# A change to a kernel

A Trainium2 kernel in Tile. Each change is traced through the code before it is run; then its result is given, and at the end why.

## The inputs

From the reference program:

~~~python
D_MODEL = 2048
BATCH = 1
SEQ = 256
DEPTH = 2
DEC_BATCH = 8
DEC_SEQ = 8
PAST_LEN = 1024
PAGE_SIZE = 128
EPS = 1e-6
NEG = -1e30
N_EVEN = (DEPTH + 1) // 2
N_ODD = DEPTH // 2
D_CONV = D_MODEL // 2
CONV_W = 31
HEAD_DIM = 128
DIL_GROUPS = ((128, 1), (512, 4), (2048, 16))
N_DGROUPS = len(DIL_GROUPS)
HEADS_PER_GROUP = 4
D_ATT = N_DGROUPS * HEADS_PER_GROUP * HEAD_DIM
D_ATT_OUT = HEADS_PER_GROUP * HEAD_DIM
CHUNK = 128
D_GATE = D_MODEL
N_SG = 8
D_SG = D_GATE // N_SG
N_MEM = 256
MEM_HEADS = 4
MEM_HEAD_DIM = 128
D_MEMATT = MEM_HEADS * MEM_HEAD_DIM
D_FF = 4 * D_MODEL
kernel_name = 'hybrid_conv_dilated_gmlp_decoder_step'
~~~

The reference program's inputs, by name, type and shape:

~~~text
x_prompt: float32 [1, 256, 2048]
x_sample: float32 [8, 8, 2048]
mem_prompt: float32 [1, 256, 2048]
state_conv: float32 [1, 8, 30, 1024]
cache_k_w128: float32 [1, 8, 128, 4, 128]
cache_v_w128: float32 [1, 8, 128, 4, 128]
cache_k_w512: float32 [1, 8, 512, 4, 128]
cache_v_w512: float32 [1, 8, 512, 4, 128]
cache_k_w2048: float32 [1, 8, 1024, 4, 128]
cache_v_w2048: float32 [1, 8, 1024, 4, 128]
cache_mem_k: float32 [2, 8, 256, 4, 128]
cache_mem_v: float32 [2, 8, 256, 4, 128]
g_mix: float32 [2, 2048]
w_in_e: float32 [1, 2048, 6656]
conv_w: float32 [1, 31, 1024]
conv_b: float32 [1, 1024]
conv_ln_g: float32 [1, 1024]
conv_ln_b: float32 [1, 1024]
q_norm_e: float32 [1, 3, 128]
k_norm_e: float32 [1, 3, 128]
w_out_e: float32 [1, 1536, 2048]
w_in_o: float32 [1, 2048, 4096]
b_in_o: float32 [1, 4096]
v_ln_g: float32 [1, 2048]
v_ln_b: float32 [1, 2048]
w_s: float32 [1, 8, 128, 128]
b_s: float32 [1, 8, 128]
w_out_o: float32 [1, 2048, 2048]
g_xmem: float32 [2, 2048]
g_mem: float32 [2, 2048]
wq_mem: float32 [2, 2048, 512]
wk_mem: float32 [2, 2048, 512]
wv_mem: float32 [2, 2048, 512]
q_norm_mem: float32 [2, 128]
k_norm_mem: float32 [2, 128]
wo_mem: float32 [2, 512, 2048]
g_ffn: float32 [2, 2048]
w_ffn1: float32 [2, 2048, 8192]
w_ffn2: float32 [2, 8192, 2048]
~~~

## The kernel

This version passes the check below. Parts that the changes do not touch are left out, as marked.

~~~python
import concourse.bass as bass
from concourse import bass_isa, mybir
F32 = mybir.dt.float32
F32R = mybir.dt.float32r
BF16 = mybir.dt.bfloat16
AF = mybir.ActivationFunctionType
ALU = mybir.AluOpType
AX = mybir.AxisListType
PSUM = bass.MemoryType.PSUM
P = 128
T = 320
TP = 256
D = 2048
EPS = 1e-6
NEG = -1e30
QS = 128 ** -0.5
A_ORDER = ("C0 Q0 Q1 C1 Q2 C2 Q3 Q4 C3 Q5 C4 Q6 Q7 C5 Q8 C6 R0 C7 R1 R2 R3 R4 R5 R6 R7 R8").split()
def a_cols(name):
    n = int(name[1:])
    if name[0] == "C":
        return [n * P, 1024 + n * P]
    kind, g = divmod(n, 3)
    h0 = 0 if name[0] == "Q" else 2
    return [2048 + kind * 1536 + (g * 4 + h0 + e) * P for e in range(2)]
def stream_order():
    out = []
    def memkv(l, part):
        for k in range(0, 16, 2):
            out.append((part, l, [k, k + 1], None))
    def gemm(name, l, ks, cols):
        for i in range(0, len(ks), 4):
            out.append((name, l, ks[i:i + 4], cols))
    def pairs(name, l, ks, n, off=0):
        for p in range(n):
            gemm(name, l, ks, [off + 2 * p * P, off + (2 * p + 1) * P])
# ... lines 36 to 59 left out
CC = {}
def _cc():
    n = 0
    for nm, w in (("g_mix0", 16), ("g_mix1", 16), ("g_xmem0", 16), ("g_xmem1", 16), ("g_mem0", 16), ("g_mem1", 16),
                  ("g_ffn0", 16), ("g_ffn1", 16), ("conv_w", 8 * 31), ("conv_b", 8), ("ln_g", 8), ("ln_b", 8),
                  ("qn", 3), ("kn", 3), ("b_in", 32), ("vln_g", 16), ("vln_b", 16), ("qnm", 2), ("knm", 2),
                  ("ident", 128)):
        CC[nm] = (n, n + w)
        n += w
    return n
NG = 128
NCC = _cc()
SC = 128 + 512 + 512
SW = SC + 96
MW = SW + 384 + 768
def program(nc, tc, i, o):
    import itertools
    from contextlib import ExitStack
    uid = itertools.count()
    order = stream_order()
    NH = len(order)
    mm = nc.tensor.matmul
    act = nc.scalar.activation
    V = nc.vector
    es = ExitStack()
    base = es.enter_context(tc.tile_pool(name="base", bufs=1))
    wpool = es.enter_context(tc.tile_pool(name="wpool", bufs=3))
    pg = es.enter_context(tc.tile_pool(name="pg", bufs=2, space=PSUM))
    es.enter_context(tc.manual_schedule())
    def mk(pool, shape, tag, dt=F32, bufs=None):
        kw = {} if bufs is None else {"bufs": bufs}
        return pool.tile(list(shape), dt, tag=tag, name=f"{tag}_{next(uid)}", **kw)
    def bc(ap, n):
        return ap.unsqueeze(1).to_broadcast([ap.shape[0], n, ap.shape[-1]])
    RAW, LOOK = 4, 3
    st = {"dma": 0, "split": 0, "use": 0, "look": LOOK}
    raws, split = {}, {}
    def dma_to(n):
        while st["dma"] <= min(n, NH - 1):
            t = mk(wpool, [P, 1024], "raw", bufs=RAW)
            nc.sync.dma_start(out=t, in_=i["wall"][st["dma"]])
            raws[st["dma"]] = t
            st["dma"] += 1
    def split_to(n):
        while st["split"] <= min(n, NH - 1):
            h = st["split"]
            dma_to(h + RAW - 1)
            src = raws.pop(h)
            hi = mk(wpool, [P, 1024], "whi", F32R, LOOK + 1)
            lo = mk(wpool, [P, 1024], "wlo", F32R, LOOK + 1)
            nc.scalar.copy(out=hi, in_=src)
            V.tensor_sub(out=lo, in0=src, in1=hi.bitcast(F32))
            split[h] = (hi, lo)
            st["split"] += 1
    def take():
        n = st["use"]
        split_to(n + st["look"])
        split.pop(n - 1, None)
        st["use"] += 1
        return split[n]
    lanes = {}
    often = {"att", "prm", "pr", "sa", "x", "new"}
    def lane(name, gen):
        lanes.setdefault(name, []).append(gen)
    def step(name):
        q = lanes.get(name)
        while q:
            try:
                next(q[0])
                return True
            except StopIteration:
                q.pop(0)
        return False
    def mini():
        for name in list(lanes):
            if name in often:
                step(name)
    def pump():
        for name in ("evac", "conv", "evac", "conv"):
            step(name)
        for name in list(lanes):
            if name not in ("evac", "conv"):
                step(name)
    def pause(n):
        for _ in range(n):
            yield
    def drain(*names):
        n = 0
        while any(lanes.get(k) for k in names or list(lanes)):
            pump()
            n += 1
            assert n < 5000, {k: len(v) for k, v in lanes.items()}
    posts = []
    def flush():
        while posts:
            posts.pop(0)()
    def products(ps, acts, ks, nk):
# ... lines 157 to 159 left out
        for e, k in enumerate(ks):
# ... lines 161 to 167 left out
            if e == 1:
                mini()
    def gemm(acts, evac, nk=None, after=None):
        nk = nk or 2 * len(acts[0])
        ps = mk(pg, [P, 2, 512], "g")
        for k in range(0, nk, 4):
            products(ps, acts, range(k, k + 4), nk)
            if k + 4 == nk:
                evac(ps)
            if after:
                after(k // 4)
            pump()
    gain, cst = mk(base, [P, NG], "gain"), mk(base, [P, NCC - NG], "cst")
    ones = mk(base, [P, P], "ones")
    small = mk(base, [P, 3], "eps")
    epst = small[:, :1]
    nc.gpsimd.memset(ones, 1.0)
    nc.gpsimd.memset(epst, EPS)
    def cc(name, j=0):
        c = CC[name][0] + j
        return gain[:, c:c + 1] if c < NG else cst[:, c - NG:c - NG + 1]
    ident = cst[:, CC["ident"][0] - NG:]
    def across(dst, src):
        nc.gpsimd.partition_all_reduce(dst, src, P, bass_isa.ReduceOp.add)
    def newton(ps, n, s, a, beside=None, root=True):
        if root:
            act(out=s, in_=ps, func=AF.Abs_reciprocal_sqrt, bias=epst, scale=1.0 / n)
        act(out=a, in_=s, func=AF.Square)
        if beside:
            beside()
        V.scalar_tensor_tensor(out=a, in0=ps, scalar=n * EPS, in1=a, op0=ALU.add, op1=ALU.mult)
        V.tensor_scalar(out=a, in0=a, scalar1=-0.5 / n, scalar2=1.5, op0=ALU.mult, op1=ALU.add)
    def slot(pool, name, n):
        return ([mk(pool, [P, 2, T], f"{name}h{p}", F32R, 1) for p in range(n)],
                [mk(pool, [P, 2, T], f"{name}l{p}", F32R, 1) for p in range(n)])
    def split2(src, hi, lo):
        nc.scalar.copy(out=hi, in_=src)
        V.tensor_sub(out=lo, in0=src, in1=hi.bitcast(F32))
    def gsplit(src, g, hi, lo):
        act(out=hi, in_=src, func=AF.Copy, scale=g)
        V.scalar_tensor_tensor(out=lo, in0=src, scalar=g, in1=hi.bitcast(F32), op0=ALU.mult, op1=ALU.subtract)
    rcol = small[:, 1:3]
    mrow = []
    def memstat(new):
        piece = {}
        def load(q):
            if q < 8:
                piece[q] = new("mraw", [P, 2, TP], F32)
                nc.sync.dma_start(out=piece[q], in_=i["mem"][q])
        load(0)
        load(1)
        acc = new("macc", [P, 2, TP], F32)
        yield
        for q in range(8):
            yield
            sq = piece[q] if q else acc
            act(out=sq, in_=piece[q], func=AF.Square)
            if q:
                V.tensor_add(out=acc, in0=acc, in1=sq)
            load(q + 2)
        V.tensor_add(out=acc[:, 0, :], in0=acc[:, 0, :], in1=acc[:, 1, :])
        yield
        ps = mk(pa, [P, 512], "a")
        mm(out=ps[:, :TP], lhsT=ones, rhs=acc[:, 0, :], start=True, stop=True)
        s, r = new("mrs", [P, TP], F32), new("mr", [P, TP], F32)
        newton(ps[:, :TP], D, s, r)
        V.tensor_mul(out=r, in0=r, in1=s)
        mrow.append(r)
        t = acc.rearrange("p a (b c) -> p (a b) c", c=P)[:, :2, :]
        V.tensor_mul(out=t, in0=r.rearrange("p (b c) -> p b c", c=P), in1=bc(ident, 2))
        V.tensor_reduce(out=rcol, in_=t, axis=AX.X, op=ALU.add)
    def memkv(l, part, new, follow=None, deep=3):
        piece, hl = {}, {}
        def load(q):
            if q < 8:
                piece[q] = new("mraw", [P, 2, TP], F32)
                nc.sync.dma_start(out=piece[q], in_=i["mem"][q])
            elif follow and q == 8:
                follow[0]()
        def prep(k):
            q, e = divmod(k, 2)
            hl[k] = new("mhl", [P, 2, TP], F32R)
            gsplit(piece[q][:, e, :], cc(f"g_mem{l}", k), hl[k][:, 0, :], hl[k][:, 1, :])
            if e == 1:
                load(q + deep)
        def start():
            for q in range(deep):
                load(q)
        def ahead(n=4):
            while len(hl) < min(n, 16):
                prep(len(hl))
            if follow and n > 16:
                follow[1](n - 16)
        def body():
            g = mk(pg, [P, 2, 512], "g")
            for k in range(16):
                ahead(k + 5)
                if k % 2 == 0:
                    wh, wl = take()
                    flush()
                mh, ml = hl[k][:, 0, :], hl[k][:, 1, :]
                o0 = (k % 2) * 512
                if part == "K":
                    for h in range(4):
                        out = g[:, h // 2, (h % 2) * TP:(h % 2) * TP + TP]
                        w1, w2 = wh[:, o0 + h * P:o0 + h * P + P], wl[:, o0 + h * P:o0 + h * P + P]
                        mm(out=out, lhsT=w1, rhs=mh, start=(k == 0 and h % 2 == 0), stop=False, skip_group_check=True)
                        mm(out=out, lhsT=w1, rhs=ml, start=False, stop=False, skip_group_check=True)
                        mm(out=out, lhsT=w2, rhs=mh, start=False, stop=(k == 15 and h % 2 == 1), skip_group_check=True)
                else:
                    w1, w2 = wh[:, o0:o0 + 512], wl[:, o0:o0 + 512]
                    for c in range(2):
                        out = g[:, c, :]
                        m1, m2 = mh[:, c * P:c * P + P], ml[:, c * P:c * P + P]
                        mm(out=out, lhsT=m1, rhs=w1, start=(k == 0), stop=False)
                        mm(out=out, lhsT=m1, rhs=w2, start=False, stop=False)
                        mm(out=out, lhsT=m2, rhs=w1, start=False, stop=(k == 15))
                if k % 2:
                    pump()
                else:
                    mini()
            zs = []
            def scaled():
                for p in range(2):
                    z = new(f"mz{p}", [P, 2, TP], F32)
                    V.tensor_mul(out=z, in0=g[:, p, :].rearrange("p (a b) -> p a b", a=2), in1=bc(mrow[0], 2))
                    zs.append(z)
            if part == "K":
                scaled()
            if part == "V":
                for c in range(2):
                    vt = new(f"mv{c}", [P, 512], F32)
                    act(out=vt, in_=g[:, c, :], func=AF.Copy, scale=rcol[:, c:c + 1])
                    nc.gpsimd.dma_start(out=o["memv"][l, :, c, :], in_=vt)
            def finish():
                for p, z in enumerate(zs):
                    zf = z.rearrange("p a b -> p (a b)")
                    sq = new("mf0", [P, 512], F32)
                    act(out=sq, in_=zf, func=AF.Square)
                    yield
                    ps = mk(pa, [P, 512], "a")
                    mm(out=ps, lhsT=ones, rhs=sq, start=True, stop=True)
                    s, a = new("mf1", [P, 512], F32), new("mf2", [P, 512], F32)
                    newton(ps, P, s, a, lambda: V.scalar_tensor_tensor(
                        out=zf, in0=zf, scalar=cc("knm", l), in1=s, op0=ALU.mult, op1=ALU.mult))
                    out = new(f"mk{p}", [P, 512], F32) if l == 0 else zf
                    V.tensor_mul(out=out, in0=zf, in1=a)
                    nc.gpsimd.dma_start(out=o["memk"][l, p], in_=out)
            if part == "K":
                lane("fin", finish())
        return start, ahead, body
    X = slot(base, "X", 8)
    mb = mk(base, [P, MW], "mask", BF16)
    with tc.tile_pool(name="even", bufs=1) as ep, tc.tile_pool(name="pe", bufs=4, space=PSUM) as pa:
        KVR = 4
        act(out=mk(ep, [P, 1], "smx"), in_=epst, func=AF.Copy)
        nc.sync.dma_start(out=gain, in_=i["gain"])
        xt = [mk(ep, [P, 2, T], "kv", bufs=KVR) for _ in range(4)] + [mk(ep, [P, 2, T], f"y{c}") for c in (2, 3)] + \
             [mk(ep, [P, 2, T], "cbuf", bufs=2) for _ in range(2)]
        for p in range(8):
            nc.sync.dma_start(out=xt[p], in_=i["x"][:, 2 * p:2 * p + 2, :])
            if p % 2:
                dma_to(p // 2)
        nc.sync.dma_start(out=cst, in_=i["cst"])
        mst = []
        rr = []
        def prep_x(n):
            for p in (2 * n, 2 * n + 1):
                for e in range(2):
                    act(out=X[0][p][:, e, :], in_=xt[p][:, e, :], func=AF.Copy, scale=cc("g_mix0", 2 * p + e))
                for e in range(2):
                    V.scalar_tensor_tensor(out=X[1][p][:, e, :], in0=xt[p][:, e, :], scalar=cc("g_mix0", 2 * p + e),
                                           in1=X[0][p][:, e, :].bitcast(F32), op0=ALU.mult, op1=ALU.subtract)
        def sums():
            acc = mk(ep, [P, 2, T], "esq")
            for p in range(8):
                if p == 0:
                    act(out=acc, in_=xt[p], func=AF.Square)
                else:
                    sq = mk(ep, [P, 2, T], ("es", "ea")[p % 2])
                    act(out=sq, in_=xt[p], func=AF.Square)
                    V.tensor_add(out=acc, in0=acc, in1=sq)
                if p % 2:
                    yield
            load_conv(0)
            load_conv(1)
            kv_to(3)
            yield
            ps = mk(pa, [P, 512], "a")
            for e in range(2):
                mm(out=ps[:, :T], lhsT=ones, rhs=acc[:, e, :], start=(e == 0), stop=(e == 1))
            s, r = mk(ep, [P, T], "ea"), mk(ep, [P, T], "rr")
            newton(ps[:, :T], D, s, r)
            V.tensor_mul(out=r, in0=r, in1=s)
            rr.append(r)
            for e, (nm, f) in enumerate((("qn", -QS), ("kn", -1.0))):
                V.tensor_scalar_mul(gneg[:, 3 * e:3 * e + 3], cst[:, CC[nm][0] - NG:CC[nm][1] - NG], f)
        def masks():
            while not rr:
                yield
            mst.extend([mk(ep, [P, SW], "S"), mk(ep, [P, MW - SW], "Sp")])
            nc.sync.dma_start(out=mst[0], in_=i["mask"][:, :SW])
            nc.sync.dma_start(out=mst[1], in_=i["mask"][:, SW:])
            yield from pause(6)
            nc.scalar.copy(out=mb[:, :SW], in_=mst[0])
            yield
            nc.scalar.copy(out=mb[:, SW:], in_=mst[1])
        lane("masks", masks())
        ready = set()
        qk = {}
        vtok = {}
        vnew = {}
        ytile, mixo = {}, {}
        qpad = [mk(ep, [P, 4, 160], f"qpad{g}") for g in range(2)]
        ppad = [mk(ep, [P, 4, 160], f"ppad{c}") for c in range(2)]
        for t in qpad + ppad:
            nc.gpsimd.memset(t, 0.0)
        def diag(t):
            return t.rearrange("p s (j c) -> p s j c", c=40)[:, :, :, 0:8]
        cbuf = {}
        stage, moved = mk(ep, [P, 288], "stage"), []
        nc.gpsimd.memset(stage, 0.0)
        def load_conv(c):
            if c < 8:
                cbuf[c] = mk(ep, [P, 40, 38], "cbuf", bufs=2)
                nc.sync.dma_start(out=cbuf[c][:, 32:, :], in_=i["conv"][c].rearrange("p (b c) -> p b c", c=38))
        def evac_conv(c):
            def f(ps):
                while c not in cbuf or len(moved) < c:
                    step("conv")
                buf = cbuf[c]
                z = mk(ep, [P, 2, T], "ev")
                V.tensor_mul(out=z, in0=ps[:, :, :T], in1=bc(rr[0], 2))
                act(out=z[:, 1, :], in_=z[:, 1, :], func=AF.Sigmoid)
                V.tensor_mul(out=stage[:, 30:286], in0=z[:, 0, :TP], in1=z[:, 1, :TP])
                V.tensor_mul(out=buf[:, 32:, 30:], in0=z[:, 0, TP:].rearrange("p (b c) -> p b c", c=8),
                             in1=z[:, 1, TP:].rearrange("p (b c) -> p b c", c=8))
                nc.gpsimd.dma_start(out=o["conv_s"][c], in_=buf[:, 32:, :].rearrange("p b c -> p (b c)"))
                nc.gpsimd.dma_start(out=o["conv_p"][c], in_=stage[:, 256:286])
                lane("conv", conv(c, buf))
            return f
        ysum = mk(ep, [P, 2, T], "ysum")
        def conv(c, buf):
# ... lines 411 to 415 left out
            for q in range(5):
                n = min(8, 38 - 8 * q)
                nc.scalar.copy(out=buf[:, :32, 8 * q:8 * q + n], in_=stage[:, 8 * q:8 * q + TP].rearrange("p (b c) -> p b c", c=8)[:, :, :n])
            moved.append(c)
            y1 = mk(ep, [P, T], "odd").rearrange("p (b c) -> p b c", c=8)
# ... lines 421 to 431 left out
            if c == 1:
                nc.gpsimd.tensor_copy(out=ysum, in_=ytile[0])
            elif c % 2:
                V.tensor_add(out=ysum, in0=ysum, in1=ytile[c // 2])
            if c == 7:
                yield from conv_ln()
        def conv_ln():
            yield from pause(4)
            ps = mk(pa, [P, 512], "a")
            for e in range(2):
                mm(out=ps[:, :T], lhsT=ones, rhs=ysum[:, e, :], start=(e == 0), stop=(e == 1))
            mean = mk(ep, [P, T], "odd")
            nc.scalar.mul(out=mean, in_=ps[:, :T], mul=1.0 / 1024)
            sq = {}
            for p in range(5):
                if p < 4:
                    V.tensor_sub(out=ytile[p], in0=ytile[p], in1=bc(mean, 2))
                    sq[p] = mk(ep, [P, 2, T], "cbuf", bufs=2) if p else ysum
                    act(out=sq[p], in_=ytile[p], func=AF.Square)
                if p > 1:
                    V.tensor_add(out=ysum, in0=ysum, in1=sq[p - 1])
                yield
            yield from pause(4)
            ps = mk(pa, [P, 512], "a")
            for e in range(2):
                mm(out=ps[:, :T], lhsT=ones, rhs=ysum[:, e, :], start=(e == 0), stop=(e == 1))
            s, r = mk(ep, [P, T], "cbuf", bufs=2), mk(ep, [P, T], "odd")
            newton(ps[:, :T], 1024, s, r)
            V.tensor_mul(out=r, in0=r, in1=s)
            yield
# ... lines 462 to 467 left out
        def evac_head(pr, kind, g):
            def f(ps):
                z = mk(ep, [P, 2, T], f"qk{kind}{g}" if kind < 2 else "ev")
                V.tensor_mul(out=z, in0=ps[:, :, :T], in1=bc(rr[0], 2))
                if kind < 2:
                    sq = mk(ep, [P, 2, T], "esq")
                    n = mk(ep, [P, 2, T], "es")
                    act(out=sq, in_=z, func=AF.Square)
                    across(n, sq)
                    lane("evac", norm(z, n, pr, kind, g))
                else:
                    vs = z
                    nc.gpsimd.dma_start(out=o["kv"][pr, kind - 1, g], in_=vs)
                    lane("evac", values(vs, pr, g))
            return f
        def norm(dst, n, pr, kind, g):
            yield from pause(4)
            s, a = mk(ep, [P, 2, T], "esq"), mk(ep, [P, 2, T], "ea")
            act(out=s, in_=n, func=AF.Abs_reciprocal_sqrt, bias=epst, scale=1.0 / P)
            yield
            act(out=a, in_=s, func=AF.Square, scale=(0.5 / P) ** 0.5)
            V.scalar_tensor_tensor(out=a, in0=n, scalar=P * EPS, in1=a, op0=ALU.add, op1=ALU.mult)
            V.scalar_tensor_tensor(out=a, in0=a, scalar=1.5, in1=s, op0=ALU.subtract, op1=ALU.mult)
            V.scalar_tensor_tensor(out=dst, in0=dst, scalar=gneg[:, 3 * kind + g:3 * kind + g + 1], in1=a, op0=ALU.mult, op1=ALU.mult)
            if kind == 1:
                nc.gpsimd.dma_start(out=o["kv"][pr, 0, g], in_=dst)
            qk[pr, kind, g] = dst
            ready.add((pr, kind, g))
            yield
        vcat = {}
        def values(vs, pr, g):
            yield
            yield
            if g == 0:
                vcat[pr] = mk(ep, [P, 4, 96], "vcat")
            nc.gpsimd.tensor_copy(out=vcat[pr].rearrange("p (h b) c -> p h b c", h=2)[:, :, :, 32 * g:32 * g + 32],
                                  in_=vs[:, :, TP:].rearrange("p h (b c) -> p h b c", c=32))
            n = mk(pa, [P, 512], "a")
            for e in range(4):
                nc.tensor.transpose(n[:, e * P:e * P + P], vs[:, e // 2, (e % 2) * P:(e % 2) * P + P], ident)
            vt = mk(ep, [P, 4, P], f"vtok{g}")
            nc.scalar.copy(out=vt.rearrange("p a b -> p (a b)"), in_=n)
            vtok[pr, g] = vt
            if g == 2:
                yield
                yield
                n = mk(pa, [P, 512], "a")
                for s in range(4):
                    nc.tensor.transpose(n[:96, s * P:s * P + P], vcat[pr][:, s, :], ident)
                vn = mk(ep, [P, 4, P], "vnew")
                nc.scalar.copy(out=vn[:96].rearrange("p a b -> p (a b)"), in_=n[:96])
                vnew[pr] = vn
            ready.add((pr, 2, g))
# ... lines 521 to 523 left out
        def kv_to(n):
            while kvn[0] <= min(n, 71):
                t = mk(ep, [P, 1024], "kv", bufs=KVR)
                nc.sync.dma_start(out=t, in_=i["kv"][kvn[0]])
                kvt[kvn[0]] = t
                kvn[0] += 1
        AHEAD = 5
        def wait(*keys):
            while not all(k in ready for k in keys):
                yield
        def mix(pr, h, t, src):
            if pr == 0:
                if 0 not in mixo:
                    mixo[0] = mk(ep, [P, 2, T], "mixo")
                nc.scalar.copy(out=mixo[0][:, h, t], in_=src)
            else:
                split2(src, M[0][5][:, h, t], M[1][5][:, h, t])
        def attention(pr):
            S = mk(ep, [P, SW], "S")
            yield from wait((pr, 0, 0))
            def place(g):
                for h in range(2):
                    src = qk[pr, 0, g][:, h, TP:].rearrange("p (s j c) -> p s j c", j=4, c=8)
                    nc.gpsimd.tensor_copy(out=diag(qpad[g % 2])[:, 2 * h:2 * h + 2], in_=src)
# ... lines 548 to 579 left out
            mx, sm, pw = mk(ep, [P, 2], "smx"), mk(ep, [P, 2], "ssm"), S[:, :P]
            V.tensor_reduce(out=mx[:, 0:1], in_=S[:, :SC], axis=AX.X, op=ALU.max, negate=True)
            act(out=S[:, :SC], in_=S[:, :SC], func=AF.Exp, bias=mx[:, 0:1], accum_out=sm[:, 0:1])
            yield from pause(5)
            po = mk(pa, [P, 512], "a")
            def weights(c):
                ps = mk(pa, [P, 512], "a")
                n = min(2, 9 - c)
                for e in range(n):
                    nc.tensor.transpose(ps[:, e * P:e * P + P], S[:, (c + e) * P:(c + e) * P + P], ident)
                for e in range(n):
                    nc.scalar.copy(out=diag(ppad[(c + e) % 2]), in_=ps[:, e * P:e * P + P].rearrange("p (s j c) -> p s j c", j=4, c=8))
            weights(0)
            lane("new", attention_new(pr, S, mx, sm))
            yield from pause(3)
            for c in range(9):
# ... lines 596 to 609 left out
            yield
            yield from wait((pr, "new"), *[(pr, 2, g) for g in range(3)])
            act(out=oc, in_=po[:, :P], func=AF.Copy, scale=mx[:, 0:1])
            yield
            ps = mk(pa, [P, 512], "a")
            for s in range(4):
                mm(out=ps[32 * s:32 * s + 32, :P], lhsT=pw[:96, 32 * s:32 * s + 32], rhs=vnew[pr][:96, s, :], start=True, stop=True)
            V.scalar_tensor_tensor(out=oc, in0=ps[:, :P], scalar=mx[:, 1:2], in1=oc, op0=ALU.mult, op1=ALU.add)
            yield
            yield
            ps = mk(pa, [P, 512], "a")
            nc.tensor.transpose(ps[:, :P], oc, ident)
            mix(pr, slice(0, 2), slice(TP, T), ps[:, :P].rearrange("p (h t) -> p h t", h=2))
        def attention_new(pr, S, mx, sm):
            yield from wait(*[(pr, 1, g) for g in range(3)])
            yield from pause(4)
            ps = mk(pa, [P, 512], "a")
            for g in range(3):
                for s in range(4):
                    h, c = s // 2, TP + 32 * (s % 2)
                    mm(out=ps[32 * s:32 * s + 32, 32 * g:32 * g + 32], lhsT=qk[pr, 0, g][:, h, c:c + 32],
                       rhs=qk[pr, 1, g][:, h, c:c + 32], start=True, stop=True)
            new, nm, rs = S[:, SC:], mk(ep, [P, 1], "snm"), mk(ep, [P, 1], "srs")
            V.tensor_add(out=new, in0=ps[:, :96], in1=mb[:, SC:SW])
            V.tensor_reduce(out=mx[:, 1:2], in_=new, axis=AX.X, op=ALU.max, negate=True)
            act(out=new, in_=new, func=AF.Exp, bias=mx[:, 1:2], accum_out=sm[:, 1:2])
            V.tensor_reduce(out=nm, in_=mx, axis=AX.X, op=ALU.min)
            act(out=mx, in_=mx, func=AF.Exp, bias=nm, scale=-1.0)
# ... lines 638 to 641 left out
            yield from pause(4)
            ps = mk(pa, [P, 512], "a")
            nc.tensor.transpose(ps[:96, :P], new, ident)
            nc.scalar.copy(out=S[:96, :P], in_=ps[:96, :P])
            ready.add((pr, "new"))
            yield
        def prompt(pr):
            yield from wait(*[(pr, e, g) for e in range(2) for g in range(3)])
            pts = []
            yield from pause((16, 4)[pr])
            for h in range(2):
                qk_ = [(qk[pr, 0, g][:, h, :], qk[pr, 1, g][:, h, :]) for g in range(3)]
                Sp = mk(ep, [P, 1152], "Sp")
                ps, n = mk(pa, [P, 512], "a"), [mk(pa, [P, 512], "a") for _ in range(2)]
                for g, (q, k) in enumerate(qk_):
                    mm(out=ps[:, g * P:g * P + P], lhsT=q[:, :P], rhs=k[:, :P], start=True, stop=True)
                for g, (q, k) in enumerate(qk_):
                    mm(out=n[g // 2][:, g % 2 * TP:g % 2 * TP + TP], lhsT=q[:, P:TP], rhs=k[:, :TP], start=True, stop=True)
                pm, pd = mk(ep, [P, 2], "pmx"), mk(ep, [P, 2], "psm")
                V.tensor_add(out=Sp[:, :384], in0=ps[:, :384], in1=mb[:, SW:SW + 384])
                V.tensor_add(out=Sp[:, 384:896], in0=n[0], in1=mb[:, SW + 384:SW + 896])
                V.tensor_add(out=Sp[:, 896:], in0=n[1][:, :TP], in1=mb[:, SW + 896:])
                for e, (lo, hi) in enumerate(((0, 384), (384, 1152))):
                    V.tensor_reduce(out=pm[:, e:e + 1], in_=Sp[:, lo:hi], axis=AX.X, op=ALU.max, negate=True)
                yield
                for e, (lo, hi) in enumerate(((0, 384), (384, 1152))):
                    act(out=Sp[:, lo:hi], in_=Sp[:, lo:hi], func=AF.Exp, bias=pm[:, e:e + 1], accum_out=pd[:, e:e + 1])
                yield
                V.reciprocal(out=pd, in_=pd)
                V.tensor_scalar_mul(Sp[:, :384], Sp[:, :384], pd[:, 0:1])
                V.tensor_scalar_mul(Sp[:, 384:], Sp[:, 384:], pd[:, 1:2])
                yield from pause(6)
                pt = mk(ep, [P, 3, 384], "pt", bufs=2)
                turned = [mk(pa, [P, 512], "a") for _ in range(3)]
                for g, dst in enumerate(turned):
                    nc.tensor.transpose(dst[:, :P], Sp[:, g * P:g * P + P], ident)
                    for c in range(2):
                        nc.tensor.transpose(dst[:, P + c * P:2 * P + c * P], Sp[:, 384 + g * TP + c * P:384 + g * TP + c * P + P], ident)
                for g, dst in enumerate(turned):
                    nc.scalar.copy(out=pt[:, g, :], in_=dst[:, :384])
                pts.append(pt)
                yield
                yield
                yield
            yield from wait(*[(pr, 2, g) for g in range(3)])
            yield
            for h in range(2):
                ps = mk(pa, [P, 512], "a")
                for g in range(3):
                    mm(out=ps[:, :TP], lhsT=vtok[pr, g][:, 2 * h, :], rhs=pts[h][:, g, :TP], start=(g == 0), stop=False)
                    mm(out=ps[:, P:TP], lhsT=vtok[pr, g][:, 2 * h + 1, :], rhs=pts[h][:, g, TP:], start=False, stop=(g == 2))
                mix(pr, h, slice(0, TP), ps[:, :TP])
                yield
        lane("att", attention(0))
        lane("att", attention(1))
        lane("prm", prompt(0))
        lane("prm", prompt(1))
        M = ([], [])
        def parts(src):
            p = len(M[0])
            for e in range(2):
                M[e].append(mk(base, [P, 2, T], f"X{'hl'[e]}{p}", F32R, 1))
            if src is not None:
                split2(src, M[0][p], M[1][p])
        def tail(q):
            if q == 1:
                drain("conv")
            if q:
                parts(ytile[2 * q - 2])
                parts(ytile[2 * q - 1])
            if q == 2:
                assert len(lanes["att"]) < 2 and len(lanes["prm"]) < 2
                parts(mixo[0])
                parts(None)
        def late(f):
            def wait_r(ps):
                while not rr:
                    yield
                f(ps)
            return lambda ps: f(ps) if rr else lane("evac", wait_r(ps))
        def begin(q):
            st["look"] = min(q + 2, LOOK)
            if q < 2:
                prep_x(q + 2)
            if q == 2:
                lane("x", sums())
        st["look"] = 1
        prep_x(0)
        split_to(0)
        prep_x(1)
        for at, nm in enumerate(A_ORDER):
            n = int(nm[1:])
            f = evac_conv(n) if nm[0] == "C" else evac_head("QR".index(nm[0]), n // 3, n % 3)
            gemm(X, late(f), after=begin if at == 0 else (lambda q: tail(q) if q < 3 else None) if nm == "R8" else None)
        first = [mk(pg, [P, 2, 512], "g") for _ in range(2)]
        for ps in first:
# ... lines 738 to 741 left out
    pn = es.enter_context(tc.tile_pool(name="pn", bufs=1, space=PSUM))
    pa = es.enter_context(tc.tile_pool(name="pa", bufs=2, space=PSUM))
    xp = es.enter_context(tc.tile_pool(name="xp", bufs=1))
# ... lines 745 to 748 left out
    def residual(gain, dst):
        sqs, late = {}, [lambda: None]
        def parts(p):
            for e in range(2):
                act(out=dst[0][p][:, e, :], in_=x[p][:, e, :], func=AF.Copy, scale=cc(gain, 2 * p + e))
            if p == 0:
                sqs[0] = accx[0] = mk(xp, [P, 2, T], "xacc")
            else:
                sqs[p] = mk(xp, [P, 2, T], "xsq", bufs=2)
            act(out=sqs[p], in_=x[p], func=AF.Square)
        def rest(p):
            for e in range(2):
                V.scalar_tensor_tensor(out=dst[1][p][:, e, :], in0=x[p][:, e, :], scalar=cc(gain, 2 * p + e),
                                       in1=dst[0][p][:, e, :].bitcast(F32), op0=ALU.mult, op1=ALU.subtract)
            if p:
                V.tensor_add(out=accx[0], in0=accx[0], in1=sqs[p])
        def make(p):
            def f(ps):
                V.tensor_add(out=x[p], in0=x[p], in1=ps[:, :, :T])
                if gain is None:
                    nc.sync.dma_start(out=o["y"][:, 2 * p:2 * p + 2, :], in_=x[p])
                    return
                late[0]()
                late[0] = lambda: rest(p)
                posts.append(lambda: parts(p))
                if p == 7:
                    flush()
                    late[0]()
            return f
        return make
    class Later:
        def __init__(self):
            self.r = None
        def __call__(self):
            half, tot = accx[0][:, 0, :], accx[0][:, 1, :]
            V.tensor_add(out=half, in0=half, in1=tot)
            across(tot, half)
            yield
            yield
            s, r = mk(xp, [P, T], "rs"), mk(xp, [P, T], "rr", bufs=2)
            newton(tot, D, s, r)
            V.tensor_mul(out=r, in0=r, in1=s)
            self.r = r
    def rlane():
        w = Later()
        lane("rms", w())
        return w
    def memattn(l, before):
        with tc.tile_pool(name=f"mem{l}", bufs=1) as mp:
            KV = 3
            kvt = {}
            turn = {"K0": itertools.cycle(("Xh6", "Xl6", "Xl7", "Xh0", "Xl0", "Xh1", "Xl1")),
                    "K1": itertools.cycle([f"X{c}{n}" for n in (2, 3, 4, 5) for c in "hl"]),
                    "V": itertools.cycle([f"Y{c}{n}" for n in range(4) for c in "hl"]),
                    "mf": itertools.cycle(("Xl6", "Xl7")), "mraw": itertools.cycle(("xacc", "xsq", "xsq"))}
            def room(which):
                def new(name, shape, dt):
                    if name in ("mf0", "mf1", "mf2"):
                        return mk(base, shape, next(turn["mf"]), dt, 1)
                    if name == "mhl":
                        return mk(xp if which == "V" else base, shape, next(turn[which]), dt, 1)
                    if name in ("mv0", "mv1"):
                        return mvt[:, int(name[2]), :]
                    if name in ("mk0", "mk1"):
                        return mkt[:, 2 * int(name[2]):2 * int(name[2]) + 2, :].rearrange("p a b -> p (a b)")
                    if name == "macc":
                        return mk(base, shape, "Xh7", dt, 1)
                    if name == "mraw" and which != "K0":
                        t = next(turn[name])
                        return mk(xp, shape, t, dt, {"xacc": 1, "xsq": 2}[t])
                    if name in ("mrs", "mr"):
                        return mk(*((xp, [P, T], "rs") if name == "mrs" else (mp, shape, "mr")), dt)[:, :TP]
                    return mk(xp, shape, "z", dt, 2)
                return new
            vstart, vahead, vbody = memkv(l, "V", room("V"))
            mkt, mvt, have = mk(mp, [P, 4, TP], "mk"), mk(mp, [P, 2, 512], "mv"), []
            def load(n):
                kvt[n] = mk(mp, [P, 2048], "kv", bufs=KV)
                nc.sync.dma_start(out=kvt[n], in_=i["memc"][l, n // 4, n % 4])
            def early():
                for n in range(KV):
                    for _ in range(4):
                        yield
                    load(n)
                for p in range(2 * l):
                    yield from pause(2)
                    nc.sync.dma_start(out=mkt[:, 2 * p:2 * p + 2, :], in_=o["memk"][l, p].rearrange("d (h n) -> d h n", h=2))
            lane("early", early())
            if l == 0:
                start1, ahead1, body1 = memkv(1, "K", room("K1"))
                start0, ahead0, body0 = memkv(0, "K", room("K0"), follow=(start1, ahead1), deep=2)
                lane("stat", memstat(room("K0")))
                src = before(lambda p: {6: start0, 7: lambda: ahead0(3)}.get(p, lambda: None)())
                assert mrow
                r = rlane()
                body0()
                body1()
                drain("early")
            else:
                src = before()
                drain("early")
                r = rlane()
            def kv_used(n):
                for k in range(len(kvt), min(8, n + KV)):
                    load(k)
            qg = mk(mp, [P, 1], "qg")
            V.tensor_scalar_mul(qg, cc("qnm", l), QS)
            qpad, ppad = mk(base, [P, 4, 160], "Xl2", F32, 1), [mk(base, [P, 4, 160], f"Xl{3 + c}", F32, 1) for c in range(2)]
            for t in [qpad] + ppad:
                nc.gpsimd.memset(t, 0.0)
            def diag(t):
                return t.rearrange("p s (j c) -> p s j c", c=40)[:, :, :, 0:8]
            O = slot(base, "X", 2)
            q, ready, scored, weighed = {}, set(), set(), set()
            def evac(p):
                def f(ps):
                    z = mk(base, [P, 2, T], f"Xh{2 + p}", F32, 1)
                    V.tensor_mul(out=z, in0=ps[:, :, :T], in1=bc(r.r, 2))
                    sq = mk(base, [P, 2, T], "Xh4", F32, 1)
                    act(out=sq, in_=z, func=AF.Square)
                    lane("evac", norm(z, sq, p))
                return f
            def norm(z, sq, p):
                yield
                yield
                n = mk(pn, [P, 2, 512], "n")
                for e in range(2):
                    mm(out=n[:, e, :T], lhsT=ones, rhs=sq[:, e, :], start=True, stop=True)
                a = mk(base, [P, 2, T], "Xh5", F32, 1)
                newton(n[:, :, :T], P, sq, a, lambda: V.scalar_tensor_tensor(
                    out=z, in0=z, scalar=qg, in1=sq, op0=ALU.mult, op1=ALU.mult))
                V.tensor_mul(out=z, in0=z, in1=a)
                q[p] = z
                while p and 0 not in scored:
                    yield
                for h in range(2):
                    nc.gpsimd.tensor_copy(out=diag(qpad)[:, 2 * h:2 * h + 2],
                                          in_=z[:, h, TP:].rearrange("p (s j c) -> p s j c", j=4, c=8))
                ready.add(p)
                yield
            def prompt():
                pts = []
                def weights(h):
                    qh = q[h // 2][:, h % 2, :]
                    ps = mk(pa, [P, 512], "a")
                    for c in range(2):
                        mm(out=ps[:, c * TP:c * TP + TP], lhsT=qh[:, c * P:c * P + P], rhs=mkt[:, h, :], start=True, stop=True)
                    S = mk(base, [P, 2, TP], "Xh6" if h % 2 else "Xl5", F32, 1)
                    mx, sm = mk(mp, [P, 2], "pmx"), mk(mp, [P, 2], "psm")
                    V.tensor_reduce(out=mx, in_=ps.rearrange("p (c n) -> p c n", c=2), axis=AX.X, op=ALU.max, negate=True)
                    for c in range(2):
                        act(out=S[:, c, :], in_=ps[:, c * TP:c * TP + TP], func=AF.Exp, bias=mx[:, c:c + 1], accum_out=sm[:, c:c + 1])
                    V.reciprocal(out=sm, in_=sm)
                    for c in range(2):
                        V.tensor_scalar_mul(S[:, c, :], S[:, c, :], sm[:, c:c + 1])
                    return S
                def turned(h, S):
                    ps = mk(pa, [P, 512], "a")
                    for kc in range(2):
                        for c in range(2):
                            nc.tensor.transpose(ps[:, (2 * kc + c) * P:(2 * kc + c + 1) * P], S[:, c, kc * P:kc * P + P], ident)
                    pts.append(mk(base, [P, 512], ("Xh7", "Xl6", "Xh4", "Xh5")[h], F32, 1))
                    nc.scalar.copy(out=pts[h], in_=ps)
                for p in range(2):
                    while p not in ready:
                        yield
                    yield from pause((4, 2)[p])
                    S = [weights(2 * p)]
                    yield from pause(2)
                    S.append(weights(2 * p + 1))
                    yield from pause(1)
                    for e in range(2):
                        yield from pause(2)
                        turned(2 * p + e, S[e])
                yield from pause(1)
                while not have:
                    yield
                yield
                for p in range(2):
                    both = mk(pn, [P, 2, 512], "n") if p == 0 else [mk(pa, [P, 512], "a") for _ in range(2)]
                    outs = [both[e] if p else both[:, e, :] for e in range(2)]
                    for h, ps in enumerate(outs, 2 * p):
                        for kc in range(2):
                            mm(out=ps[:, :TP], lhsT=mvt[:, kc, h * P:h * P + P], rhs=pts[h][:, kc * TP:kc * TP + TP],
                               start=(kc == 0), stop=(kc == 1))
                    for e, ps in enumerate(outs):
                        split2(ps[:, :TP], O[0][p][:, e, :TP], O[1][p][:, e, :TP])
            def sample():
                for p in range(2):
                    while p not in ready:
                        yield
                    yield from pause((5, 2)[p])
                    ps = mk(pn, [P, 2, 512], "n")[:, 0, :]
                    for j in range(4):
                        kt = kvt[4 * p + j // 2]
                        for s in range(4):
                            c = (4 * (j % 2) + s) * TP
                            mm(out=ps[32 * s:32 * s + 32, :TP], lhsT=qpad[:, s, 32 * j:32 * j + 32], rhs=kt[:, c:c + TP],
                               start=(j == 0), stop=(j == 3))
                    kv_used(4 * p + 2)
                    scored.add(p)
                    S = mk(mp, [P, TP], "Ss")
                    mx, sm = mk(mp, [P, 1], "smx"), mk(mp, [P, 1], "ssm")
                    V.tensor_reduce(out=mx, in_=ps[:, :TP], axis=AX.X, op=ALU.max, negate=True)
                    act(out=S, in_=ps[:, :TP], func=AF.Exp, bias=mx, accum_out=sm)
                    V.reciprocal(out=sm, in_=sm)
                    yield from pause(3)
                    ps = mk(pa, [P, 512], "a")
                    for c in range(2):
                        nc.tensor.transpose(ps[:, c * P:c * P + P], S[:, c * P:c * P + P], ident)
                    for c in range(2):
                        nc.scalar.copy(out=diag(ppad[c]), in_=ps[:, c * P:c * P + P].rearrange("p (s j c) -> p s j c", j=4, c=8))
                    yield from pause(3)
                    while p and not have:
                        yield
                    ps = mk(pa, [P, 512], "a")
                    for c in range(2):
                        vt = kvt[4 * p + 2 + c]
# ... lines 967 to 974 left out
                    yield from pause(3)
                    ps = mk(pa, [P, 512], "a")
                    nc.tensor.transpose(ps[:, :P], ob, ident)
                    split2(ps[:, :P].rearrange("p (h t) -> p h t", h=2), O[0][p][:, :, TP:], O[1][p][:, :, TP:])
            lane("sa", sample())
            lane("pr", prompt())
            gemm(src, evac(0), after=lambda q: vstart() if q == 3 else None)
            gemm(src, evac(1), after=lambda q: vahead(6) if q == 2 else None)
            vbody()
            have.append(1)
# ... lines 985 to 1011 left out
    def ffn(l, src, gain):
        r = rlane()
        dst = None
        for c in range(4):
            H = slot(base, "X", 8)
            def evac(p):
                def f(ps):
                    z = mk(xp, [P, 2, T], "z", bufs=2)
                    V.tensor_mul(out=z, in0=ps[:, :, :T], in1=bc(r.r, 2))
                    V.scalar_tensor_tensor(out=z, in0=z, scalar=0.0, in1=z, op0=ALU.max, op1=ALU.mult)
                    split2(z, H[0][p], H[1][p])
                return f
            for p in range(8):
                gemm(src, evac(p))
            last = c == 3
            if last and gain:
# ... lines 1028 to 1033 left out
                    def add(ps, p=p):
                        V.tensor_add(out=x[p], in0=x[p], in1=ps[:, :, :T])
                    gemm(H, add)
        return dst
    def odd(src):
        with tc.tile_pool(name="odd", bufs=1) as op:
# ... lines 1040 to 1043 left out
            nc.sync.dma_start(out=tri, in_=i["tri"])
            vt = [mk(base, [P, 2, T], f"Xl{p}", F32, 1) for p in range(8)]
            u = {}
            vs = {}
            def gelu(ps, dst, off):
                z = mk(xp, [P, 2, T], "z", bufs=2)
                V.tensor_mul(out=z, in0=ps[:, :, :T], in1=bc(r.r, 2))
                for e in range(2):
                    act(out=dst[:, e, :], in_=z[:, e, :], func=AF.Gelu, bias=cc("b_in", off + e))
            def evac_v(p):
                def f(ps):
                    gelu(ps, vt[p], 16 + 2 * p)
                    if p == 0:
                        vs[0] = mk(xp, [P, 2, T], "xacc")
                        nc.gpsimd.tensor_copy(out=vs[0], in_=vt[0])
                    else:
                        V.tensor_add(out=vs[0], in0=vs[0], in1=vt[p])
                return f
            def evac_u(p):
                def f(ps):
                    u[p] = mk(op, [P, 2, T], "u", bufs=8)
                    gelu(ps, u[p], 2 * p)
                return f
            G = ([], [])
            def mixer():
# ... lines 1069 to 1073 left out
                V.tensor_add(out=half, in0=half, in1=tot)
                across(tot, half)
                yield
                mean = mk(op, [P, T], "mean")
                nc.scalar.mul(out=mean, in_=tot, mul=1.0 / D)
                sq = {}
                for p in range(9):
                    if p < 8:
                        V.tensor_sub(out=vt[p], in0=vt[p], in1=bc(mean, 2))
                        sq[p] = mk(xp, [P, 2, T], "xsq", bufs=2) if p else vsum
                        act(out=sq[p], in_=vt[p], func=AF.Square)
                    if p > 1:
                        V.tensor_add(out=vsum, in0=vsum, in1=sq[p - 1])
                    yield
                V.tensor_add(out=half, in0=half, in1=tot)
                across(tot, half)
                yield
                yield
                s, rs = mk(xp, [P, T], "rs"), mk(op, [P, T], "vr")
                newton(tot, D, s, rs)
                V.tensor_mul(out=rs, in0=rs, in1=s)
                tks, bsts = {}, {}
                def affine(p):
                    bsts[p] = mk(op, [P, T], "bst", bufs=3)
                    nc.sync.dma_start(out=bsts[p], in_=i["bs"][p])
                    V.tensor_mul(out=vt[p], in0=vt[p], in1=bc(rs, 2))
                    for e in range(2):
                        V.tensor_scalar(out=vt[p][:, e, :], in0=vt[p][:, e, :], scalar1=cc("vln_g", 2 * p + e),
                                        scalar2=cc("vln_b", 2 * p + e), op0=ALU.mult, op1=ALU.add)
                    nc.gpsimd.dma_start(out=o["chunkv"][p], in_=vt[p][:, :, TP:])
                def turned(p):
                    ps, p2 = mk(pa, [P, 512], "a"), mk(pa, [P, 512], "a")
                    for c in range(2):
                        for e in range(2):
                            nc.tensor.transpose(ps[:, (2 * c + e) * P:(2 * c + e + 1) * P], vt[p][:, e, c * P:c * P + P], ident)
                    for e in range(2):
                        nc.tensor.transpose(p2[:, e * P:e * P + P], vt[p][:, e, T - P:], ident)
                    tk = tks[p] = mk(op, [P, 768], "tk")
                    nc.scalar.copy(out=tk[:, :512], in_=ps)
                    nc.scalar.copy(out=tk[:, 512:], in_=p2[:, :TP])
                def gate(p):
                    tk = tks[p]
# ... lines 1116 to 1148 left out
    def even_out(beside):
        dst = slot(*srcslot, 8)
        res = residual("g_xmem0", dst)
        for p in range(2):
            products(first[p], M, range(8, 12), 12)
            res(p)(first[p])
            pump()
        for p in range(2, 8):
            gemm(M, res(p), nk=12)
            beside(p)
        return dst
    def odd_out():
        for p in range(1, 8):
            gemm(G, res(p))
        return dst
    Y = memattn(0, even_out)
    Y = ffn(0, Y, "g_mix1")
    G, dst, res = odd(Y)
    Y = memattn(1, odd_out)
# ... lines 1168 to 1171 left out
OUTS = {
# ... lines 1173 to 1175 left out
def layout(d):
# ... lines 1177 to 1200 left out
    def put(name, v):
        lo, hi = CC[name]
        c[:, lo:hi] = v
# ... lines 1204 to 1270 left out
    a["wsb"][64:] = np.tile(ws[:, :8, :8].transpose(2, 0, 1), (8, 1, 8))
# ... lines 1272 to 1276 left out
    row = np.concatenate([bs, bs, np.tile(bs[:, :8], (1, 8))], 1)
# ... lines 1278 to 1296 left out
def kernel(**inputs):
    import concourse.bacc as _bacc
    import concourse.tile as _tile
    from concourse.bass_utils import run_bass_kernel_spmd as _run
    arrays = layout(inputs)
    nc = _bacc.Bacc("TRN2", target_bir_lowering=False, num_devices=1)
    ins = {k: nc.dram_tensor(f"in_{k}", v.shape, F32, kind="ExternalInput").ap() for k, v in arrays.items()}
    outs = {k: nc.dram_tensor(f"out_{k}", s, F32, kind="ExternalOutput").ap() for k, s in OUTS.items()}
    with _tile.TileContext(nc) as tc:
        program(nc, tc, ins, outs)
    r = _run(nc, [{f"in_{k}": v for k, v in arrays.items()}], core_ids=[0])
    return collect({k: r.results[0][f"out_{k}"] for k in OUTS})
~~~

## The check

Each version is built for the chip and then run in the instruction-level simulator with its race detector on. The run must end, and the outputs must be finite and agree with the reference within bounds. A version can fail by a data race, a semaphore race, a deadlock, NaN or inf, wrong values, a read of memory that it has not written, or a refusal by the build. The simulator fills memory that was never written with NaN and refuses most reads of bytes that still belong to an earlier tile. Tile gives a tile its slot at its first write; tiles of one tag take their slots in the order in which the code first writes them, while other ready work may be reordered; a deadlock over slots is found when the kernel is built.

## Change 1, to the kernel above

~~~diff
--- before.py
+++ after.py
@@ -302,12 +302,12 @@
             def finish():
                 for p, z in enumerate(zs):
                     zf = z.rearrange("p a b -> p (a b)")
-                    sq = new("mf0", [P, 512], F32)
+                    sq, ps = new("mf0", [P, 512], F32), new("mf1", [P, 512], F32)
                     act(out=sq, in_=zf, func=AF.Square)
+                    across(ps, sq)
                     yield
-                    ps = mk(pa, [P, 512], "a")
-                    mm(out=ps, lhsT=ones, rhs=sq, start=True, stop=True)
-                    s, a = new("mf1", [P, 512], F32), new("mf2", [P, 512], F32)
+                    yield
+                    s, a = sq, new("mf2", [P, 512], F32)
                     newton(ps, P, s, a, lambda: V.scalar_tensor_tensor(
                         out=zf, in0=zf, scalar=cc("knm", l), in1=s, op0=ALU.mult, op1=ALU.mult))
                     out = new(f"mk{p}", [P, 512], F32) if l == 0 else zf
@@ -800,7 +800,7 @@
             turn = {"K0": itertools.cycle(("Xh6", "Xl6", "Xl7", "Xh0", "Xl0", "Xh1", "Xl1")),
                     "K1": itertools.cycle([f"X{c}{n}" for n in (2, 3, 4, 5) for c in "hl"]),
                     "V": itertools.cycle([f"Y{c}{n}" for n in range(4) for c in "hl"]),
-                    "mf": itertools.cycle(("Xl6", "Xl7")), "mraw": itertools.cycle(("xacc", "xsq", "xsq"))}
+                    "mf": itertools.cycle(("Xl6", "Xl7", "Xh7")), "mraw": itertools.cycle(("xacc", "xsq", "xsq"))}
             def room(which):
                 def new(name, shape, dt):
                     if name in ("mf0", "mf1", "mf2"):
@@ -864,26 +864,24 @@
                 def f(ps):
                     z = mk(base, [P, 2, T], f"Xh{2 + p}", F32, 1)
                     V.tensor_mul(out=z, in0=ps[:, :, :T], in1=bc(r.r, 2))
-                    sq = mk(base, [P, 2, T], "Xh4", F32, 1)
+                    sq, n = mk(base, [P, 2, T], "Xh4", F32, 1), mk(base, [P, 2, T], "Xl7", F32, 1)
                     act(out=sq, in_=z, func=AF.Square)
-                    lane("evac", norm(z, sq, p))
+                    across(n, sq)
+                    lane("evac", norm(z, sq, n, p))
                 return f
-            def norm(z, sq, p):
-                yield
-                yield
-                n = mk(pn, [P, 2, 512], "n")
-                for e in range(2):
-                    mm(out=n[:, e, :T], lhsT=ones, rhs=sq[:, e, :], start=True, stop=True)
+            def norm(z, sq, n, p):
+                yield
+                yield
                 a = mk(base, [P, 2, T], "Xh5", F32, 1)
-                newton(n[:, :, :T], P, sq, a, lambda: V.scalar_tensor_tensor(
+                newton(n, P, sq, a, lambda: V.scalar_tensor_tensor(
                     out=z, in0=z, scalar=qg, in1=sq, op0=ALU.mult, op1=ALU.mult))
                 V.tensor_mul(out=z, in0=z, in1=a)
                 q[p] = z
                 while p and 0 not in scored:
                     yield
                 for h in range(2):
-                    nc.gpsimd.tensor_copy(out=diag(qpad)[:, 2 * h:2 * h + 2],
-                                          in_=z[:, h, TP:].rearrange("p (s j c) -> p s j c", j=4, c=8))
+                    nc.scalar.copy(out=diag(qpad)[:, 2 * h:2 * h + 2],
+                                   in_=z[:, h, TP:].rearrange("p (s j c) -> p s j c", j=4, c=8))
                 ready.add(p)
                 yield
             def prompt():
~~~

### Trace

**Step 1. Inventory, in the diff's order.**
- `finish()`: the ones-matmul into a `pa` tile "a" goes. `ps` (mf1) becomes an SBUF tile beside `sq` (mf0), `across(ps, sq)` runs on GpSimd, a second `yield` is added per trip, `s` reuses `sq`, and `a` is mf2.
- `turn["mf"]`: the cycle becomes Xl6, Xl7, Xh7.
- `evac(p)`: a new tile `n` under tag Xl7 (`base`, one buffer), plus `across(n, sq)`.
- `norm`: takes `n`, drops the `pn` tile and its two matmuls, keeps two yields, and calls `newton(n, ...)`.
- The qpad copy moves from GpSimd to ScalarE.

**Step 2. Operands of the new GpSimd reductions.** The Trainium skill's GPSIMD page says that engine cannot touch PSUM and serves cross-partition reduction. `across(ps, sq)` has two SBUF F32 [P, 512] tiles, and `across(n, sq)` two SBUF F32 [P, 2, 320] tiles. `sq` is filled by the Square activation in the line above each. The sum over 128 partitions lands on all partitions, which is what `ones` as lhsT gave. The operands are legal and the values equivalent.

**Step 3. Aliasing `s = sq` in finish.** `newton` writes `s` with `act(out=s, in_=ps...)`. The last reader of the squares is `across`, and `ps` depends on it, so the overwrite follows. `a` receives `Square(s)`, and the beside lambda multiplies zf by `s`. The old `norm` already had this form with `sq` as `s`. No value is lost.

**Step 4. The mf tags of the first finish.** Names are drawn in the order mf0, mf1, mf2, so each trip gets sq = Xl6, ps = Xl7, a = Xh7. Three draws per trip over a cycle of three keep this mapping. Xh7 earlier held `macc`. In `memstat` the last use of it is the `tensor_reduce` in the same resumption as `mrow.append(r)`, and `assert mrow` stands before `body0()`, so it is finished. Xl6 and Xl7 also hold K0's `mhl` tiles, whose readers are body0's matmuls, all traced before body0 adds its "fin" lane. Body1 uses Xh2 to Xl5 only.

**Step 5. How many pumps the first finish gets.** One resumption reaches the first yield of p = 0, the second its second yield, the third does newton for p = 0 and `across` for p = 1, the fourth reaches the second yield of p = 1, and the fifth does newton for p = 1 and ends. Five resumptions are needed, where the old code needed three. `body1` pumps on odd k, eight times, and "fin" is not in `often`, so `mini` does not step it. The first finish ends inside body1.

**Step 6. Pumps available to the second finish.** Body1 adds its "fin" lane after its last pump. `drain("early")` follows. The early lane at l = 0 needs 13 resumptions. `even_out` gives two pumps for the `first` tiles and six gemms with nk = 12, so 2 + 18 = 20, and body0 and body1 give more. Early is already empty, so this drain pumps zero times. The second finish starts untouched in `gemm(src, evac(0), ...)`. `src` has eight tiles, so nk = 16: k = 0, 4, 8, 12, with one pump at the end of each. `evac(ps)` is called in the round k = 12, before that round's pump.

**Step 7. Running these rounds for tag Xl7.**
- k = 0 pump: finish p = 0 writes sq in Xl6 and `across` writes ps in Xl7.
- k = 4 pump: second yield.
- k = 8 pump: newton for p = 0 reads Xl7. Then p = 1 opens a fresh Xl6 and a fresh Xl7 tile and issues `across(ps, sq)`.
- k = 12: `evac(0)` writes z (Xh2) and sq (Xh4), opens `n` in Xl7 and issues `across(n, sq)`. The finish tile of p = 1 in Xl7 has not yet been read by its newton.

Question: does the finish's newton come in time? The k = 12 pump steps "evac" twice, taking `norm` through both yields, and then steps "fin" once, which only reaches p = 1's second yield. Next is `gemm(src, evac(1), ...)`, k = 0 pump: "evac" is stepped first, and `norm` issues `newton(n, ...)`. Only afterwards does the loop over the other lanes step "fin", which issues `newton(ps, ...)` for p = 1.

**Step 8. The waits that result.** Xl7 has one buffer. `across(n, sq)` is the first write of `n` and must wait until the p = 1 `ps` is released, after the `act(out=s, in_=ps...)` and the `scalar_tensor_tensor` reading `ps`. On ScalarE, the code has `act(out=s, in_=n...)` of `norm` ahead of that finish activation. The first needs `across(n, sq)` complete; that needs the slot; the slot needs the second, which stands behind the first. The Trainium skill's PSUM page says ScalarE and VectorE queues are strict FIFO, so once issued in this order neither can move. VectorE shows the same pattern: `norm`'s operations on `n` precede the finish's.

**Step 9. Could order on the engine break the cycle?** Only if the finish's ready activation is placed ahead of the waiting one when instructions are ordered. The program enters `tc.manual_schedule()`, which points to code order per engine, and the lanes with their counted pauses exist to set that order. If ready work were hoisted, the slot would free itself, so some doubt remains. The old code did not depend on this: its second finish ended at the k = 8 pump, before `evac(0)`, and `n` lay in PSUM.

**Step 10. The second trip of evac.** `evac(1)` opens Xl7 again at k = 12 of its gemm. `norm(0)` has read its `n` at the k = 0 pump. In layer 1 there is no K part, hence no finish, so the conflict belongs to layer 0 alone.

**Step 11. The qpad copy on ScalarE.** It copies SBUF F32 into the same strided view, and tile dependencies order it after z's multiply and before `sample`'s matmuls. For p = 1 it still sits behind `while p and 0 not in scored`. This closes.

**Step 12. Removed PSUM uses.** `norm` no longer takes the `pn` bank and `finish` no longer takes an "a" tile. That removes waits only; `sample` and `prompt` still open their own "n" tiles before use.

**Step 13. Weighing.** The arithmetic and operands hold. The fault is the Xl7 overlap: the lengthened second finish still holds its p = 1 sum there when `evac(0)` reduces into Xl7, and its reader follows `norm`'s reader on ScalarE. In code order that is a closed cycle over one slot, which the build should report. The forecast is a deadlock, with the remaining chance on the finish's activation being hoisted.

Verdict before the run: it deadlocks (chance of passing: 12 in 100).

### Result

The version deadlocked.

~~~text
DeadlockException: Deadlock detected!
Tile Xl7_952_6689 (needed by I-6691, InstPartitionAllReduce from kernel.py::191) is waiting for a slot of tag 'Xl7' of pool 'base' (bufs=1); all of that tag's slots are held by Xl7_946_6653.
Tile raw_965_6776 (needed by I-6777, InstDMACopy from kernel.py::100) is waiting for a slot of tag 'raw' of pool 'wpool' (bufs=4); all of that tag's slots are held by raw_941_6614, raw_947_6656, raw_957_6699, raw_962_6746.
If the tiles on a line above must be live at the same time, raise bufs= for their tag or give some of them another tag.
  line 1303, in kernel: with _tile.TileContext(nc) as tc:
~~~

## Trying a fix

Step 8 found this cycle: Xl7_952_6689, needed by reduction I-6691, is `n` of `evac(0)`; holder Xl7_946_6653 is the second finish's p = 1 `ps`. The raw_965_6776 line, at I-6777, is likely backlog. `n` needs a slot whose last reader precedes `norm`'s; `xp`'s "z" supplies it.

~~~diff
--- before.py
+++ after.py
@@ -865,5 +865,5 @@
                     z = mk(base, [P, 2, T], f"Xh{2 + p}", F32, 1)
                     V.tensor_mul(out=z, in0=ps[:, :, :T], in1=bc(r.r, 2))
-                    sq, n = mk(base, [P, 2, T], "Xh4", F32, 1), mk(base, [P, 2, T], "Xl7", F32, 1)
+                    sq, n = mk(base, [P, 2, T], "Xh4", F32, 1), mk(xp, [P, 2, T], "z", F32, 2)
                     act(out=sq, in_=z, func=AF.Square)
                     across(n, sq)
~~~

Tag "z" has two buffers. The second finish's p = 0 tile is last read by its `memk` DMA, issued at the k = 8 pump, before `evac(0)`; `n` takes that slot while p = 1 keeps the other. By `evac(1)` both earlier users have been read. Shape and buffer count match existing "z" tiles, so space stays equal. The left-out lines may hold "z" tiles, and the ScalarE qpad copy is still untested; both risks look small. Chance of passing: 85 in 100.

The patched version passed the check.

The pass confirms that `n` under "z" ends the slot cycle and that its two buffers suffice in this build. It was not run on a chip. The patch cures the fault: both reductions stay on GpSimd and the longer finish stays. It gives up a buffer of "z" for the life of `n`. By the same count, one more `pump()` before the gemm of `evac(0)` would put the finish's last `newton` ahead of `norm`'s; that was not run. The forecast's remark on left-out lines was a guess.

## Why change 1 failed

A tile that waits because all slots of its tag are held must not be needed by an instruction that stands, on an in-order engine, ahead of a use that must end before any of those slots is freed. The rule is from code and message: Xl7 has `bufs=1`, and under `manual_schedule()` the engine order was kept. The passing kernel was protected because `norm` put `n` in `pn`, and its finish needed three resumptions.

On a chip. The build stops while the instructions are being ordered, so no program exists and nothing reaches a chip.

The trace in hindsight. The forecast was right, by the real cause; steps 6 to 8 decided it and hold. Recounting confirms 13 resumptions for early, 20 pumps in `even_out`, and three resumptions for the old finish.

Step 12 is false in "the `pn` bank": `[P, 2, 512]` in F32 is 4096 bytes per partition, two banks of 2 KiB. It does not touch the verdict.

Step 9 left open whether the finish's activation would be hoisted; the deadlock settles that it was not. The matching of the two tiles to finish and `evac(0)` rests on the code, and the counters in the names fit it: `raw_947`, opened in round k = 12, lies between the two Xl7 tiles. The patched version moves only `n`, and its pass bears the cause out.

To carry over. When a change lengthens a generator lane by a yield and also gives a neighbouring lane a tile of a tag that both then share, count pumps for both lanes and compare the order in which their readers are issued on each engine with the order in which the slot must pass.
